# A change to a kernel

A Trainium2 kernel in Tile. Each change is traced through the code before it is run; then its result is given, and at the end why.

## The inputs

From the reference program:

~~~python
D_MODEL = 1024
BATCH = 1
SEQ = 512
DEPTH = 2
CHUNK = 64
Q_BLOCK = 128
HEAD_DIM = 128
N_MIX_HEADS = D_MODEL // HEAD_DIM
MIX_WIDTH = N_MIX_HEADS * HEAD_DIM
A_HEADS = N_MIX_HEADS // 2
B_HEADS = N_MIX_HEADS - A_HEADS
C_HEADS = N_MIX_HEADS // 2
D_HEADS = N_MIX_HEADS - C_HEADS
A_HALF = HEAD_DIM // 2
A_W = A_HEADS * HEAD_DIM
B_W = B_HEADS * HEAD_DIM
C_W = C_HEADS * HEAD_DIM
D_W = D_HEADS * HEAD_DIM
CONV_W = 4
ROPE_THETA = 10000.0
RMS_EPS = 1e-6
PLE_DIM = 256
N_GROUPS = 4
EXPERTS_PER_GROUP = 4
N_EXPERTS = N_GROUPS * EXPERTS_PER_GROUP
TOP_K_IN_GROUP = 2
EXPERT_FF = D_MODEL // 2
EVEN_SPLITS = (A_W, A_W, A_W, B_W, B_W, B_W, B_W, B_HEADS, B_HEADS)
ODD_SPLITS = (C_W, C_W, C_W, C_W, C_HEADS, C_HEADS, D_W, D_W, D_W, D_HEADS)
EVEN_IN = sum(EVEN_SPLITS)
ODD_IN = sum(ODD_SPLITS)
kernel_name = 'hybrid_chunk_causal_trunk'
_first_inputs = setup_inputs
_narrow_inputs = setup_inputs
~~~

The reference program's inputs, by name, type and shape:

~~~text
x: float32 [1, 512, 1024]
p: float32 [2, 1, 512, 256]
norm_mix: float32 [2, 1024]
norm_ffn: float32 [2, 1024]
norm_final: float32 [1024]
ab_w_in: float32 [1, 1024, 3592]
ab_w_out: float32 [1, 1024, 1024]
a_lam_q1: float32 [1, 64]
a_lam_k1: float32 [1, 64]
a_lam_q2: float32 [1, 64]
a_lam_k2: float32 [1, 64]
a_subln: float32 [1, 128]
b_conv: float32 [1, 4, 1024]
b_igate_bias: float32 [1, 4]
b_fgate_bias: float32 [1, 4]
b_norm: float32 [1, 128]
cd_w_in: float32 [1, 1024, 3596]
cd_w_out: float32 [1, 1024, 1024]
c_conv: float32 [1, 4, 1536]
c_a_log: float32 [1, 4]
c_dt_bias: float32 [1, 4]
c_norm: float32 [1, 128]
d_fgate_bias: float32 [1, 4]
moe_w_group: float32 [2, 1024, 4]
moe_b_group: float32 [2, 4]
moe_w_router: float32 [2, 1024, 16]
moe_b_router: float32 [2, 16]
moe_w_gate: float32 [2, 16, 1024, 512]
moe_w_up: float32 [2, 16, 1024, 512]
moe_w_down: float32 [2, 16, 512, 1024]
ple_w_gate: float32 [2, 1024, 1024]
ple_w_proj: float32 [2, 256, 1024]
~~~

## The kernel

This version passes the check below. Parts that the changes do not touch are left out, as marked.

~~~python
import math
from contextlib import ExitStack
import concourse.bass as bass
import concourse.tile as tile
from concourse import mybir
from concourse._compat import with_exitstack
F32 = mybir.dt.float32
F32R = mybir.dt.float32r
BF = mybir.dt.bfloat16
I32 = mybir.dt.int32
AF = mybir.ActivationFunctionType
OP = mybir.AluOpType
AX = mybir.AxisListType
S = 512
DM = 1024
T = 4
KD = 8
NH = 4
HD = 128
NE = 16
FF = 512
EPS = 1e-6
NEG = -1e30
NX = 7
C_ID, C_IOTA, C_I16, C_E128, C_ONE, C_PIDX, C_GLOB = 0, 128, 256, 272, 288, 289, 296
C_MT, C_CH, C_LT, C_SEL, C_LOAD = 296, 424, 552, 680, 392
C_MN, C_COS, C_SIN, C_EVEN = 688, 1200, 1712, 1536
C_BAND, C_MP, C_MS, C_ODD, C_END = 2224, 3120, 3248, 1152, 3376
P_SUB, P_BN, P_CN, P_CB, P_CC, P_GE, P_GO, P_RB, P_END = 0, 1, 2, 3, 35, 83, 86, 89, 91
LAST = 0
EARLY, AFTER = 4, 2
RINGS = (1, 1, 1, 1, 0, 0, 0, 2, 2, 2, 3, 2, 2)
HB, XB, YB, SB = 2, 2, 2, 2
RAW, SPLIT, LOW, MORE = 3, 4, 4, 5
AHEAD = (1, 1)
PRE = 2
RB = {"v": 4, "w": 8, "c0": 10, "c1": 10}
PB = {"m": 4, "w": 4}
ODD_ORDER = ["C0", "C1", "V", "D0", "C2", "D1", "C3", ("C0", "C1"), "D2", ("D0", "C2"), "D3", ("D1", "C3"), ("D2", "D3")]
EVEN_OUT = [(0, 1, 2, 3), (4, 5, 6, 7)]
def _head(name):
    return int(name[1]) + (NH if name[0] == "D" else 0)
def _outs(heads):
    return [("out", nh, heads[i], heads[i + 1]) for nh in range(2) for i in range(0, len(heads), 2)]
def _layer_units(layer):
    if layer == 0:
        u = [("T", 2, k) for k in range(4)] + [("gates", 0)]
        for n in range(NH):
# ... lines 49 to 52 left out
        for heads in EVEN_OUT:
            u += _outs(heads)
    else:
        u = [("gates", 1)]
        for o in ODD_ORDER:
            if o == "V":
                u += [("T", 8, k) for k in range(4)]
            elif isinstance(o, tuple):
                u += _outs([_head(n) for n in o])
            else:
                u += [("F", i, int(o[1])) for i in ((0, 1, 2, 3) if o[0] == "C" else (6, 7))]
    if len(u) % 2:
        u += [("pad",)]
    for e in range(NE + 1):
        u += [(m, e, k) if e < NE else ("pad",) for m in ("gate", "up") for k in range(4)]
        u += [("down", e - 1, k) if e else ("pad",) for k in range(4)]
    u += [("p", layer), ("pp", 0), ("pp", 1)]
    for nh in range(2):
        u += [("pg", nh, k) for k in range(4)]
    return u + [("pad",)]
UNITS = _layer_units(0) + _layer_units(1)
PADS = [0]
for c in range(len(UNITS) // 2):
    PADS.append(PADS[-1] + (UNITS[2 * c] == UNITS[2 * c + 1] == ("pad",)))
FIRST = [[i for i, u in enumerate(UNITS) if u == ("gate", 0, 0)][l] // 2 for l in range(2)]
@with_exitstack
def tile_hybrid_trunk(ctx, tc, x, wst, gains, small, lam, rwt, cst, out, stop=None):
    nc = tc.nc
    def pool_(name, bufs, **k):
        return tc.tile_pool(name=name, bufs=bufs, reuse_waits="tile", **k)
    const = ctx.enter_context(pool_("const", 1))
    st = ctx.enter_context(pool_("st", 2))
    dram = ctx.enter_context(tc.tile_pool(name="dram", bufs=1, space=bass.MemoryType.DRAM))
    mm = nc.tensor.matmul
# ... lines 87 to 91 left out
    h = const.tile([128, T, DM], F32, name="h")
    sm = const.tile([128, P_END], F32, name="sm")
    cs = const.tile([128, C_GLOB], F32, name="cs")
    ident = cs[:, C_ID:C_ID + 128]
    iota = cs[:, C_IOTA:C_IOTA + 128]
    epsc = const.tile([128, 1], F32, name="epsc")
    nc.vector.memset(epsc, EPS)
    onesb = const.tile([128, 128], BF, name="onesb")
    nc.vector.memset(onesb, 1.0)
    identb = const.tile([128, 128], BF, name="identb")
    maskc = const.tile([128, 128], BF, name="maskc")
    maskq = const.tile([128, 128], BF, name="maskq")
    ltri = const.tile([128, 128], BF, name="ltri")
    sel = const.tile([36, NH], F32R, name="sel")
    class W:
# ... lines 107 to 110 left out
        next = 0
        loaded = {}
        more = None
        rings = None
        base = 0
    rawp = ctx.enter_context(pool_("rawp", RAW))
    wp = ctx.enter_context(pool_("wp", SPLIT))
    gp = ctx.enter_context(pool_("gp", 1))
    xt = [None, None]
    def transposed(cx):
        xtp = cx.enter_context(pool_("xt", 1))
        xt[:] = [xtp.tile([128, KD, S], F32R, name="xt" + i) for i in "hl"]
    def banks(cx, **n):
        W.psum = cx.enter_context(pool_("psum", 1, space=bass.MemoryType.PSUM))
        W.banks = n
        W.ring = "w"
    def pm(shape):
        return W.psum.tile(shape, F32, name="m", bufs=W.banks["m"])
    def pw(shape):
        n = W.ring if W.ring in W.banks else "w"
        return W.psum.tile(shape, F32, name=n, bufs=W.banks[n])
    def gain_bc(i, eng=None):
        g = gp.tile([128, DM], F32, name="gbc")
        (eng or nc.sync).dma_start(out=g, in_=gains[i:i + 1, :].to_broadcast([128, DM]))
        return g
    def load(src, eng=None, pool=None, c=None):
        ring = pool or rawp
        if W.rings and not pool:
            ring = W.rings[RINGS[(c - W.base - PADS[c]) % len(RINGS)]]
        r = ring.tile([128, 2, 1024], F32, name="raw")
        (eng or nc.sync).dma_start(out=r, in_=src)
        return r
    def split(src, a=None):
        hi = wp.tile([128, 1024], F32R, name="whi")
        nc.scalar.copy(hi, src)
        lo = wp.tile([128, 1024], F32R, name="wlo")
        nc.vector.tensor_sub(lo, src, hi.bitcast(F32))
        if a:
            return (hi.rearrange("p (a b) -> p a b", a=a), lo.rearrange("p (a b) -> p a b", a=a))
        return hi, lo
    def ahead(eng=None, pool=None):
        c = W.next
        if 2 * c >= len(UNITS):
            return
        W.loaded[c] = load(wst[c], eng, pool, c)
        W.next += 1
    def load_x(t):
        nc.sync.dma_start(out=h[:, t, :], in_=x[t * 128:(t + 1) * 128, :])
    load_x(0)
    nc.sync.dma_start(out=cs, in_=cst[:, :C_GLOB])
    gain = gain_bc(0)
    ahead()
    for t in range(1, T):
        load_x(t)
    nc.sync.dma_start(out=sm, in_=small)
    nc.vector.tensor_copy(identb, ident)
    def unit(kind, a=None):
        while UNITS[W.pos][0] == "pad":
            W.pos += 1
        assert UNITS[W.pos][0] == kind, (UNITS[W.pos], kind)
        c, half = divmod(W.pos, 2)
        if c not in W.loaded:
            W.next = c
            ahead()
        W.pos += 1
        return split(W.loaded[c][:, half, :], a)
    def mm3(ps, l, r, start, stop):
        mm(ps, l[0], r[0], start=start, stop=False)
        mm(ps, l[0], r[1], start=False, stop=False)
        mm(ps, l[1], r[0], start=False, stop=stop)
    def norm_tile(t, gbc, xn):
        ss = st.tile([128, 2], F32, name="nss", bufs=4)
        act(xn, h[:, t, :], AF.Square, accum_out=ss[:, 0:1])
        act(ss[:, 1:2], ss[:, 0:1], AF.Ln, bias=epsc, scale=1.0 / DM)
        act(ss[:, 0:1], ss[:, 1:2], AF.Exp, scale=-0.5)
        stt(xn, h[:, t, :], ss[:, 0:1], gbc, op0=OP.mult, op1=OP.mult)
        return xn
    def to_T(src, t):
        for half in range(2):
            ps = pw([128, 4, 128])
            for d in range(4):
                k = 4 * half + d
                nc.tensor.transpose(ps[:, d, :], src[:, k * 128:(k + 1) * 128], ident)
            o = (slice(None), slice(4 * half, 4 * half + 4), slice(t * 128, (t + 1) * 128))
            nc.scalar.copy(xt[0][o], ps)
            last = nc.vector.tensor_sub(xt[1][o], ps, xt[0][o].bitcast(F32))
        return last
    def proj_f(w, parts=1):
        ps = pm([128, S])
        for i in range(parts):
            c = slice(i * S // parts, (i + 1) * S // parts)
            for k in range(KD):
                mm3(ps[:, c], (w[0][:, k, :], w[1][:, k, :]), (xt[0][:, k, c], xt[1][:, k, c]), k == 0, k == KD - 1)
        return ps
    def proj_t(emit):
        ps = [pm([128, 512]) for _ in range(T)]
        for i in range(4):
            w = unit("T", 2)
            for t in range(T):
                c = slice(t * 128, (t + 1) * 128)
                for j in range(2):
                    k = 2 * i + j
                    mm3(ps[t], (xt[0][:, k, c], xt[1][:, k, c]), (w[0][:, j, :], w[1][:, j, :]), k == 0, k == 7)
        for t in range(T):
            emit(t, ps[t])
    def values(v):
        def emit(t, ps):
            for n in range(NH):
                nc.scalar.copy(v[n][:, t, :HD], ps[:, n * 128:(n + 1) * 128])
        proj_t(emit)
    def conv_silu(tmp, ps, wcol, o, scale=1.0):
        acc = tmp()
        act(acc, ps, AF.Copy, scale=sm[:, wcol + 3:wcol + 4])
        for j in range(1, 4):
            stt(acc[:, j:], ps[:, :S - j], sm[:, wcol + 3 - j:wcol + 4 - j], acc[:, j:], op0=OP.mult, op1=OP.add)
        e = tmp()
        nc.gpsimd.tensor_scalar(e, acc, -80.0, None, op0=OP.max)
        act(e, e, AF.Exp, scale=-1.0)
        act(e, e, AF.Ln, bias=1.0)
        act(e, e, AF.Exp, scale=-1.0)
        stt(o, acc, scale, e, op0=OP.mult, op1=OP.mult)
    def rows_split(r, rows):
        nc.vector.memset(r.bitcast(F32), 0.0)
        nc.scalar.copy(r[0:4, :], rows)
        nc.vector.tensor_sub(r[32:36, :], rows, r[0:4, :].bitcast(F32))
    def bcast(rows, n):
        ps = pw([128, S])
        mm(ps, sel[:, n:n + 1].to_broadcast([36, 128]), rows, start=True, stop=True)
        return ps
    def log_sigmoid_rows(r4, ps, r0, bias):
        f, a = r4(), r4()
        ts(f, ps[r0:r0 + 4, :], bias, None, op0=OP.add)
        ts(a, f, -1.0, None, op0=OP.mult)
        tt(a, a, f, op=OP.max)
        act(a, a, AF.Exp, scale=-1.0)
        act(a, a, AF.Ln, bias=1.0)
        stt(f, f, 0.0, a, op0=OP.min, op1=OP.subtract)
        return f, a
    def cols_of(c, rows):
        ps = pw([128, T, NH])
        for t in range(T):
            nc.tensor.transpose(ps[:, t, :], rows[:, t * 128:(t + 1) * 128], ident[:4, :4])
        nc.vector.tensor_copy(c, ps)
    def mean_ln(tmp, src, scale):
        sq = tmp()
        act(sq, src, AF.Square)
        ps = pw([128, S])
        mm(ps, cs[:, C_ONE:C_ONE + 1].to_broadcast([128, 128]), sq, start=True, stop=True)
        l = tmp()
        act(l, ps, AF.Ln, bias=epsc, scale=scale)
        return l
    def out_proj(mix):
        m = len(mix)
        for nh in range(2):
            w = [unit("out", 2) for _ in range(m // 2)]
            for t in range(T):
                c = slice(t * 128, (t + 1) * 128)
                ps = pm([128, 512])
                for j in range(m):
                    x_, w_ = mix[j], w[j // 2]
                    mm3(ps, (x_[0][:, c], x_[1][:, c]), (w_[0][:, j % 2, :], w_[1][:, j % 2, :]), j == 0, j == m - 1)
                r = slice(nh * 512, (nh + 1) * 512)
                tt(h[:, t, r], h[:, t, r], ps, op=OP.add)
    def softmax_block(p, ps, n):
        nm = st.tile([128, 4], F32, name="nm", bufs=6)
        nc.vector.reduce_max(nm[:, 0:1], ps[:, :n], axis=AX.X)
        ts(nm[:, 1:2], nm[:, 0:1], -1.0, None, op0=OP.mult)
        act(p[:, :n], ps[:, :n], AF.Exp, bias=nm[:, 1:2], accum_out=nm[:, 2:3])
        nc.vector.reciprocal(nm[:, 3:4], nm[:, 2:3])
        return p, nm[:, 3:4]
    def put_T(wt, p, i):
        ps = pw([128, 4, 128])
        for j in range(i + 1):
            nc.tensor.transpose(ps[:, j, :], p[:, j * 128:(j + 1) * 128], ident)
        nc.scalar.copy(wt[:, :i + 1, i * 128:(i + 1) * 128], ps[:, :i + 1, :])
    def put_Tj(wt, p, i):
        ps = pw([128, 4, 128])
        for j in range(i + 1):
            nc.tensor.transpose(ps[:, j, :], p[:, j * 128:(j + 1) * 128], ident)
        for j in range(i + 1):
            nc.scalar.copy(wt[j][:, i * 128:(i + 1) * 128], ps[:, j, :])
    def pv(v, wt):
        o = pw([128, S])
        for j in range(T):
            w = wt[j] if isinstance(wt, list) else wt[:, j]
            mm(o[:, j * 128:], v[:, j, :HD], w[:, j * 128:], start=(j == 0), stop=(j == T - 1))
        return o
    yrow = dram.tile([(NE + NX) * 128, DM], F32, name="yrow")
    xrow = dram.tile([S, DM], F32, name="xrow")
    def norm_T(xn, g):
        for t in range(T):
            last = to_T(norm_tile(t, g, xn()), t)
        return last
    def masks(pool):
        c2 = pool.tile([128, C_LOAD], F32, name="c2", bufs=1)
        nc.sync.dma_start(out=c2, in_=cst[:, C_MT:C_MT + C_LOAD])
        nc.vector.tensor_copy(maskq, c2[:, 0:128])
        nc.vector.tensor_copy(maskc, c2[:, 128:256])
        nc.vector.tensor_copy(ltri, c2[:, 256:384])
        nc.vector.tensor_copy(sel, c2[:36, 384:384 + NH])
    def finish(pool, src, bufs=7):
        hi = pool.tile([128, S], F32R, name="mixh", bufs=bufs)
        lo = pool.tile([128, S], F32R, name="mixl", bufs=bufs)
        nc.scalar.copy(hi, src)
        nc.vector.tensor_sub(lo, src, hi.bitcast(F32))
        return hi, lo
    banks(ctx, m=4, w=4)
    def even_mixer():
        with ExitStack() as cx:
            transposed(cx)
            with pool_("np", 4) as np_:
                turned = norm_T(lambda: np_.tile([128, DM], F32, name="xn"), gain)
# ... lines 323 to 325 left out
            tmp = lambda: mp.tile([128, S], F32, name="tmp", bufs=8)
            ce = mp.tile([128, C_EVEN], F32, name="ce", bufs=1)
# ... lines 328 to 331 left out
            acol = mp.tile([128, T, NH], F32, name="acol", bufs=1)
            ecol = mp.tile([128, T, NH], F32, name="ecol", bufs=1)
            mrs = mp.tile([36, S], F32R, name="mrs", bufs=1)
            lmb = st.tile([128, 4], F32, name="lmb", bufs=1)
            sgain = st.tile([128, 1], F32, name="sgain", bufs=1)
            nlam = lmb[:, 2:3]
            lm = mp.tile([128, 4, 64], F32, name="lm", bufs=1)
            nc.sync.dma_start(out=lm, in_=lam[None].to_broadcast([128, 4, 64]))
            lmt = mp.tile([128, 2, 64], F32, name="lmt", bufs=1)
# ... lines 341 to 348 left out
            va = [mp.tile([128, T, HD + 1], F32, name="v", bufs=6) for _ in range(NH)]
# ... lines 350 to 372 left out
            def rotated():
                qk = mp.tile([128, 2, S], F32, name="qk")
                for i in range(2):
                    ps = proj_f(unit("F", 8))
                    act(qk[:, i, :], ps, AF.Copy, scale=0.125 if i == 0 else 1.0)
                sw = mp.tile([128, 2, S], F32, name="sw", bufs=1)
                for q in range(4):
                    nc.gpsimd.dma_start(out=sw[q * 32:(q + 1) * 32], in_=qk[(q ^ 1) * 32:(q ^ 1) * 32 + 32])
                nc.gpsimd.tensor_tensor(sw, sw, sinb, op=OP.mult)
                tt(qk, qk, cosb, op=OP.mult)
                tt(qk, qk, sw, op=OP.add)
                return qk
            qkn = rotated()
            for n in range(NH):
# ... lines 387 to 389 left out
                wt = mp.tile([128, 4, S], F32, name="wt", bufs=1)
                def logits(i):
                    nk = 128 * (i + 1)
                    pr = []
                    for m in range(2):
                        ps = pw([128, S])
                        r = slice(64 * m, 64 * m + 64)
                        mm(ps[:, :nk], qk[r, 0, i * 128:(i + 1) * 128], qk[r, 1, :nk], start=True, stop=False)
                        mm(ps[:, nk - 128:nk], identb, maskc, start=False, stop=True)
                        pr.append(softmax_block(tmp(), ps, nk))
                    return pr
                nxt = logits(0)
                for i in range(T):
# ... lines 403 to 406 left out
                    c1 = st.tile([128, 1], F32, name="c1", bufs=4)
# ... lines 408 to 416 left out
            vb = [mp.tile([128, T, HD + 1], F32, name="v", bufs=6) for _ in range(NH)]
# ... lines 418 to 420 left out
            og = mp.tile([128, T, 512], F32, name="og", bufs=1)
# ... lines 422 to 426 left out
            def convolved(n):
                qk = mp.tile([128, 2, S], F32, name="qk")
                q, k = qk[:, 0, :], qk[:, 1, :]
                conv_silu(tmp, proj_f(unit("F", 8)), P_CB + 4 * n, q)
                conv_silu(tmp, proj_f(unit("F", 8)), P_CB + 4 * (NH + n), k, HD ** -0.5)
                return q, k
            nxt = convolved(0)
            for n in range(NH):
# ... lines 435 to 440 left out
                at = mp.tile([128, 4, S], F32, name="wt", bufs=1)
# ... lines 442 to 453 left out
                dn = st.tile([128, 2, T], F32, name="dn")
# ... lines 455 to 474 left out
                hi = xp.tile([128, S], F32R, name="mixh", bufs=7)
                lo = xp.tile([128, S], F32R, name="mixl", bufs=7)
# ... lines 477 to 481 left out
    def odd_mixer():
        with ExitStack() as cx:
            xp = cx.enter_context(pool_("xp", 2))
            mp = cx.enter_context(pool_("mp", 2))
            tmp = lambda: mp.tile([128, S], F32, name=W.ring, bufs=RB[W.ring])
            co = mp.tile([128, C_ODD], F32, name="co", bufs=1)
# ... lines 488 to 494 left out
            bcol = mp.tile([128, T, NH], F32, name="bcol", bufs=1)
            betc = mp.tile([128, T, NH], F32, name="betc", bufs=1)
            ktc = mp.tile([128, T, NH], F32, name="ktc", bufs=1)
            brs = mp.tile([36, S], F32R, name="brs", bufs=1)
            crs = mp.tile([36, S], F32R, name="crs", bufs=1)
# ... lines 500 to 502 left out
            ea = st.tile([4, 1], F32, name="ea", bufs=1)
# ... lines 504 to 528 left out
            def mixer_c(o_, n):
# ... lines 530 to 541 left out
                dc = st.tile([128, 2, T], F32, name="dc")
# ... lines 543 to 584 left out
                for i in range(1, 7):
# ... lines 586 to 589 left out
                    if i < 6:
                        ps = pw([128, T, 128])
                        for c in range(T):
                            mm(ps[:, c, :], blk(tv, c), blk(xs, c), start=True, stop=True)
                        tt(q3(ti), q3(ti), ps, op=OP.add)
                        ps = pw([128, T, 128])
                        for c in range(T):
                            nc.tensor.transpose(ps[:, c, :], blk(ti, c), ident)
                        nc.scalar.copy(q3(tv), ps)
                    else:
                        ps = pw([128, T, 128])
                        for c in range(T):
                            mm(ps[:, c, :], blk(xs, c), blk(tv, c), start=True, stop=True)
                        tt(q3(tv), q3(tv), ps, op=OP.add)
                u, w, tb = tmp(), tmp(), tmp()
                tt(q3(tb), q3(tv), col(betc[:, :, n]), op=OP.mult)
                ps = pw([128, T, 128])
                for c in range(T):
                    mm(ps[:, c, :], blk(tb, c), blk(vt, c), start=True, stop=True)
                nc.scalar.copy(q3(u), ps)
                tt(q3(tv), q3(tv), col(ktc[:, :, n]), op=OP.mult)
                ps = pw([128, T, 128])
                for c in range(T):
                    mm(ps[:, c, :], blk(kt, c), blk(tv, c), start=True, stop=True)
                nc.scalar.copy(q3(w), ps)
                kd = tmp()
                tt(q3(kd), q3(kt), col(dc[:, 1, :]), op=OP.mult)
                o = pw([128, T, 128])
                sn = None
                for c in range(T):
                    if c:
                        ps = pw([128, 128])
                        mm(ps, blk(w, c), sn, start=True, stop=True)
                        tt(blk(u, c), blk(u, c), ps, op=OP.subtract)
                        mm(o[:, c, :], sn, blk(qd, c), start=True, stop=False)
                    mm(o[:, c, :], blk(u, c), blk(gt, c), start=(c == 0), stop=True)
                    if c < T - 1:
                        ps = pw([128, 128])
                        mm(ps, blk(kd, c), blk(u, c), start=True, stop=True)
                        s2 = mp.tile([128, 128], F32, name="state")
                        if c:
                            stt(s2, sn, dc[:, 0, c:c + 1], ps, op0=OP.mult, op1=OP.add)
                        else:
                            nc.vector.tensor_copy(s2, ps)
                        sn = s2
# ... lines 635 to 645 left out
            def mixer_d(o_, n, vd):
                q, k = tmp(), tmp()
                act(q, proj_f(unit("F", 8)), AF.Copy, scale=HD ** -0.5)
                nc.scalar.copy(k, proj_f(unit("F", 8)))
                wt = [tmp() for _ in range(T)]
                def logits(i):
                    nk = 128 * (i + 1)
                    ps = pw([128, S])
                    mm(ps[:, :nk], q[:, i * 128:nk], k[:, :nk], start=True, stop=False)
                    mm(ps[:, :nk], sel[:, n:n + 1].to_broadcast([36, 128]), crs[:, :nk], start=False, stop=False)
                    mm(ps[:, nk - 128:nk], identb, maskq, start=False, stop=True)
                    return ps
                ps = logits(0)
# ... lines 659 to 668 left out
            for o in ODD_ORDER:
# ... lines 670 to 673 left out
                elif isinstance(o, tuple):
                    out_proj([mix.pop(n) for n in o])
                elif o[0] == "C":
                    mixer_c(o, int(o[1]))
                else:
                    mixer_d(o, int(o[1]), vd)
    def moe(cx, low, layer):
        raw = gp.tile([128, KD, 20], F32, name="rw")
        nc.gpsimd.dma_start(out=raw, in_=rwt[layer])
        lowp = low.enter_context(pool_("low", LOW))
        late = low.enter_context(pool_("late", 1))
        kp_ = cx.enter_context(pool_("kp", 1, side="right"))
        W.more = cx.enter_context(pool_("more", MORE, side="right"))
        kx = low.enter_context(pool_("kx", 1, side="right"))
        cw = kp_.tile([128, 2, T], F32, name="cw")
        rowi = kp_.tile([128, 2, T], I32, name="rowi")
        exi = kp_.tile([1, 8], I32, name="exi")
        exf = kp_.tile([1, 8], F32, name="exf")
        toki = kp_.tile([128, NE], I32, name="toki")
        tokx = kp_.tile([128, NX], F32, name="tokx")
        tokn = kp_.tile([128, 1], I32, name="tokn")
        cnt = kp_.tile([128, 1], F32, name="cnt")
        slot = kp_.tile([128, 2, T], F32, name="slot")
        wx = kp_.tile([128, 2, 2, T, NX], BF, name="wx")
        W.rings = rawp, lowp, W.more, late
        W.base = FIRST[layer] - PADS[FIRST[layer]]
        stock = [c for c in range(FIRST[layer], FIRST[layer] + len(RINGS) + 6) if UNITS[2 * c] != ("pad",)][:len(RINGS)]
        def fetch(cs_, eng):
            for c in cs_:
                W.loaded[c] = load(wst[c], eng, c=c)
        fetch(stock[:EARLY], nc.gpsimd)
        eh = kx.tile([128, 2, KD, 128], F32R, name="eh")
        el = kx.tile([128, 2, KD, 128], F32R, name="el")
        def split_x(e, src):
            for half in range(2):
                ps = pw([128, 4, 128])
                for d in range(4):
                    k = 4 * half + d
                    nc.tensor.transpose(ps[:, d, :], src[:, k * 128:(k + 1) * 128], ident)
                o = (slice(None), e % 2, slice(4 * half, 4 * half + 4))
                W.turned = nc.scalar.copy(eh[o], ps)
                nc.vector.tensor_sub(el[o], ps, eh[o].bitcast(F32))
        def xpart(e, k):
            return eh[:, e % 2, k, :], el[:, e % 2, k, :]
        def gather(idx):
            xg = kx.tile([128, DM], F32, name="xg", bufs=XB)
            ins = nc.gpsimd.indirect_dma_start(out=xg, out_offset=None, in_=xrow,
                                               in_offset=bass.IndirectOffsetOnAxis(ap=idx, axis=0))
            return xg, ins
        def tokens(at, w, n, wh):
            tp = pw([128, n])
            tt(wh, iota[:, None, None, :].to_broadcast([128, 2, T, 128]),
               at[:, :, :, None].to_broadcast([128, 2, T, 128]), op=OP.is_equal)
            for t in range(T):
                for j in range(2):
                    for m in range(2):
                        mm(tp, wh[:, j, t, :], w[:, j, m, t, :], start=(t + j + m == 0), stop=(t == T - 1 and j + m == 2))
            return tp
        with ExitStack() as rx:
            ra = ExitStack()
            rp = ra.enter_context(pool_("ra", 1))
            fetch(stock[EARLY:len(RINGS) - AFTER], nc.sync)
            rw = rp.tile([128, KD, 40], F32R, name="rws")
            nc.scalar.copy(rw[:, :, 0:20], raw)
            nc.vector.tensor_sub(rw[:, :, 20:40], raw, rw[:, :, 0:20].bitcast(F32))
            g = gain_bc(2 * layer + 1)
            xns = []
            for i in range(2):
                pair = W.more.tile([128, 2, 1024], F32, name="raw")
                for t in range(2):
                    xns.append(norm_tile(2 * i + t, g, pair[:, t, :]))
            lp = pm([128, T, 40])
            rps = pm([40, S])
            rl = rp.tile([40, S], F32, name="rl")
            for i in range(2):
                for t in range(2):
                    nc.gpsimd.dma_start(out=xrow[(2 * i + t) * 128:(2 * i + t + 1) * 128, :], in_=xns[2 * i + t])
                    split_x(t, xns[2 * i + t])
                c = slice(i * 256, (i + 1) * 256)
                for k in range(KD):
                    for j in ((0, 1) if k == 0 else (1, 0)):
                        n = 20 if j else 40
                        mm(rps[:n, c], rw[:, k, :n], (eh, el)[j][:, :, k, :], start=(k == j == 0), stop=(k == KD - 1 and j == 0))
                ts(rl[:, c], rps[:, c], sm[:40, P_RB + layer:P_RB + layer + 1], None, op0=OP.add)
            fetch(stock[len(RINGS) - AFTER:len(RINGS) - LAST], nc.sync)
            for t in range(T):
                nc.tensor.transpose(lp[:, t, :], rl[:, t * 128:(t + 1) * 128], ident[:40, :40])
            ra.close()
            rp = rx.enter_context(pool_("ro", 1))
            lg = rp.tile([128, T, 20], F32, name="lg")
            nc.vector.tensor_copy(lg, lp[:, :, 0:20])
            tt(lg, lg, lp[:, :, 20:40], op=OP.add)
            i4 = cs[:, C_I16:C_I16 + 4][:, None, :]
            def first_max(v, n, name, one):
                m = rp.tile([128, n], F32, name=name + "m")
                nc.vector.reduce_max(m, v, axis=AX.X)
                b = lambda a: a[:, :, None].to_broadcast([128, n, 4])
                ii = i4.to_broadcast([128, n, 4])
                o = rp.tile([128, n, 4], F32, name=name + "o")
                tt(o, v, b(m), op=OP.is_equal)
                tt(o, o, ii, op=OP.mult)
                f = rp.tile([128, n], F32, name=name + "f")
                nc.vector.tensor_reduce(f, o, axis=AX.X, op=OP.min)
                tt(one, ii, b(f), op=OP.is_equal)
                return m
            oa = rp.tile([128, T, 5, 4], F32, name="oa")
# ... lines 780 to 782 left out
            ev = rp.tile([128, T, 4, 4], F32, name="ev")
            o2 = rp.tile([128, T, 4, 4], F32, name="o2")
# ... lines 785 to 788 left out
            ob = rp.tile([128, T, NE], BF, name="ob")
            ob4 = ob.rearrange("p t (g e) -> p t g e", g=4)
            os_ = rp.tile([128, T, 4, 4], F32, name="os")
            tt(os_, oa[:, :, 1:5, :], o2, op=OP.add)
            tt(ob4, os_, gb, op=OP.mult)
            o12 = rp.tile([128, 2, T, NE], F32, name="o12")
            for j, o in enumerate((oa[:, :, 1:5, :], o2)):
                tt(o12[:, j].rearrange("p t (g e) -> p t g e", g=4), o, gb, op=OP.mult)
            pp = pw([128, T + 1, NE])
            for t in range(T):
                for j in range(t):
                    mm(pp[:, t, :], onesb, ob[:, j, :], start=(j == 0), stop=False)
                mm(pp[:, t, :], ltri, ob[:, t, :], start=(t == 0), stop=True)
            for j in range(T):
                mm(pp[:, T, :], onesb, ob[:, j, :], start=(j == 0), stop=(j == T - 1))
            wb = rp.tile([128, 2, 2, T, NE], BF, name="wb")
            t128 = cs[:, C_E128:C_E128 + T][:, :, None]
# ... lines 806 to 809 left out
            om = rp.tile([128, 2, T, NE], F32, name="om", bufs=3)
            pos = rp.tile([128, 2, T], F32, name="pos")
            tt(om, o12, bj(pp[:, :T, :]), op=OP.mult)
            nc.vector.reduce_sum(pos, om, axis=AX.X)
            listed = nc.vector.tensor_copy(toki, tokens(pos, wb, NE, rp.tile([128, 2, T, 128], BF, name="wh")))
            (xg0, _), (xg1, second) = [gather(toki[:, e:e + 1]) for e in range(2)]
            xg = [xg0, xg1]
            with tc.issue_after(second.ins):
                fetch(stock[len(RINGS) - LAST:], nc.gpsimd)
            with tc.issue_after(W.turned.ins), tc.issue_after(listed.ins):
                pre = [unit("gate", 2) for _ in range(SPLIT)]
            split_x(0, xg0)
            tot = rp.tile([128, NE], F32, name="tot")
            nc.vector.tensor_copy(tot, pp[:, T, :])
            ext = rp.tile([128, 2, NE], F32, name="ext")
            ts(ext[:, 0, :], tot, 128.0, None, op0=OP.is_gt)
# ... lines 826 to 829 left out
            xe = rp.tile([1, 8, NE], F32, name="xe")
# ... lines 831 to 836 left out
            rb = rp.tile([128, NE], F32, name="rb")
            tt(rb, ext[:, 1, :], ext[:, 0, :], op=OP.subtract)
            ts(rb, rb, 128.0, -128.0, op0=OP.mult, op1=OP.add)
            sums = rp.tile([128, 2, 2, T], F32, name="sums")
            for i, a in enumerate((e128, rb)):
                om = rp.tile([128, 2, T, NE], F32, name="om", bufs=3)
                tt(om, o12, a[:, None, None, :].to_broadcast([128, 2, T, NE]), op=OP.mult)
                nc.vector.reduce_sum(sums[:, i], om, axis=AX.X)
            over = rp.tile([128, 2, T], F32, name="over")
            xloc = rp.tile([128, 2, T], F32, name="xloc")
            rowf = rp.tile([128, 2, T], F32, name="rowf")
# ... lines 848 to 851 left out
            tt(rowf, rowf, sums[:, 0], op=OP.add)
            nc.vector.tensor_copy(rowi, rowf)
            ts(xloc, over, 65536.0, -65536.0, op0=OP.mult, op1=OP.add)
            tt(xloc, xloc, sums[:, 1], op=OP.add)
            eqx = rp.tile([128, 2, T, NX], F32, name="eqx")
# ... lines 857 to 859 left out
            ge = rp.tile([128, 2, T, NX], F32, name="ge")
# ... lines 861 to 869 left out
            pt = rp.tile([128, T, 4], F32, name="pt")
            m12 = rp.tile([128, 2, T], F32, name="m12")
# ... lines 872 to 876 left out
            ptop = rp.tile([128, T], F32, name="ptop")
            nc.vector.reduce_sum(ptop, pt, axis=AX.X)
            nc.vector.reciprocal(ptop, ptop)
            ee = rp.tile([128, T], F32, name="ee")
            tt(ee, m12[:, 1], m12[:, 0], op=OP.subtract)
            act(ee, ee, AF.Exp)
            er = rp.tile([128, T], F32, name="er")
            ts(er, ee, 1.0, None, op0=OP.add)
            nc.vector.reciprocal(er, er)
            tt(cw[:, 0, :], er, ptop, op=OP.mult)
            tt(cw[:, 1, :], cw[:, 0, :], ee, op=OP.mult)
        with pool_("wk", 2) as wk:
            def swiglu(g, u):
                s = wk.tile([128, FF], F32, name="sg", bufs=SB)
                ts(s, g, -80.0, None, op0=OP.max)
                act(s, s, AF.Exp, scale=-1.0)
                act(s, s, AF.Ln, bias=1.0)
                act(s, s, AF.Exp, scale=-1.0)
                tt(s, s, g, op=OP.mult)
                tt(s, s, u, op=OP.mult)
                ps = pw([128, 4, 128])
                for f in range(4):
                    nc.tensor.transpose(ps[:, f, :], s[:, f * 128:(f + 1) * 128], ident)
                return ps
            def split_h(ps):
                hh = wk.tile([128, 4, 128], F32R, name="hh", bufs=HB)
                hl = wk.tile([128, 4, 128], F32R, name="hl", bufs=HB)
                nc.scalar.copy(hh, ps)
                nc.vector.tensor_sub(hl, ps, hh.bitcast(F32))
                return hh, hl
            hs = None
            for e in range(NE + 1):
                if e < NE:
                    if e + 2 < NE:
                        xg.append(gather(toki[:, e + 2:e + 3])[0])
                    gu = []
                    for m in ("gate", "up"):
                        ps = pm([128, FF])
                        for kp in range(4):
                            w = pre.pop(0) if pre else unit(m, 2)
                            for j in range(2):
                                k = 2 * kp + j
                                mm3(ps, xpart(e, k), (w[0][:, j, :], w[1][:, j, :]), k == 0, k == 7)
                        gu.append(ps)
                        if m == "gate" and e + 1 < NE:
                            split_x(e + 1, xg[e + 1])
                    if e == 0:
                        wh = wk.tile([128, FF], F32, name="sg", bufs=SB).bitcast(BF)
                        wh = wh.rearrange("p (a t b) -> p a t b", a=2, t=T)
                        nc.vector.tensor_copy(tokx, tokens(slot, wx, NX, wh))
                        nc.vector.tensor_copy(tokn, tokx[:, 0:1])
                        nc.vector.memset(cnt, 1.0)
                    with tc.high_priority(offset=40):
                        hh, hl = split_h(swiglu(*gu))
                last, hs = hs, (hh, hl)
                if e:
                    yp = [pm([128, 512]) for _ in range(2)]
                    for f in range(4):
                        w = unit("down")
                        for nh in range(2):
                            r = slice(nh * 512, (nh + 1) * 512)
                            mm3(yp[nh], (last[0][:, f, :], last[1][:, f, :]), (w[0][:, r], w[1][:, r]), f == 0, f == 3)
                    y = wk.tile([128, DM], F32, name="y", bufs=YB)
                    for nh in range(2):
                        nc.scalar.copy(y[:, nh * 512:(nh + 1) * 512], yp[nh])
                    put = nc.scalar.dma_start(out=yrow[(e - 1) * 128:e * 128, :], in_=y)
            ahead(pool=rawp)
            ahead(pool=W.more)
            pj = [W.more.tile([128, 2, 1024], F32, name="raw") for _ in range(2)]
            with tc.issue_after(put.ins):
                for _ in range(PRE):
                    ahead(nc.scalar, W.more)
            pe_ = unit("p", 2)
            w = [unit("pp", 2) for _ in range(2)]
            for t in range(T):
                c = slice(t * 128, (t + 1) * 128)
                for nh in range(2):
                    ps = pm([128, 512])
                    for j in range(2):
                        mm3(ps, (pe_[0][:, j, c], pe_[1][:, j, c]), (w[nh][0][:, j, :], w[nh][1][:, j, :]), j == 0, j == 1)
                    nc.scalar.copy(pj[t // 2][:, t % 2, nh * 512:(nh + 1) * 512], ps)
            with tc.issue_after(put.ins):
                nx = nc.values_load(exi[0:1, NX:NX + 1], min_val=0, max_val=NX,
                                    skip_runtime_bounds_check_because="1024 places fill at most 7 further blocks")
            with tc.If(nx > 0):
                with tc.For_i(0, nx, 1) as xi:
                    ex = nc.sync.value_load(exi[0:1, bass.ds(xi, 1)], min_val=0, max_val=NE - 1)
                    xgx, _ = gather(tokn)
                    eq = wk.tile([128, NX], F32, name="eq", bufs=1)
                    ef = wk.tile([128, 1], F32, name="ef", bufs=1)
                    stt(eq, cs[:, C_IOTA:C_IOTA + NX], cnt, tokx, op0=OP.is_equal, op1=OP.mult)
                    nc.vector.reduce_sum(ef, eq, axis=AX.X)
                    nc.vector.tensor_copy(tokn, ef)
                    ts(cnt, cnt, 1.0, None, op0=OP.add)
                    src = lambda c: wst[bass.ds(ex * 6 + (FIRST[layer] + c), 1)].rearrange("o p a b -> (o p) a b")
                    raw = {}
                    def part(c, i, a=None):
                        if c not in raw:
                            raw[c] = load(src(c), pool=rawp)
                        return split(raw[c][:, i, :], a)
                    split_x(0, xgx)
                    gu = []
                    for m in range(2):
                        ps = pm([128, FF])
                        for kp in range(4):
                            w = part(2 * m + kp // 2, kp % 2, 2)
                            for j in range(2):
                                k = 2 * kp + j
                                mm3(ps, xpart(0, k), (w[0][:, j, :], w[1][:, j, :]), k == 0, k == 7)
                        gu.append(ps)
                    hh, hl = split_h(swiglu(*gu))
                    yp = [pm([128, 512]) for _ in range(2)]
                    for f in range(4):
                        w = part(10 + f // 2, f % 2)
                        for nh in range(2):
                            r = slice(nh * 512, (nh + 1) * 512)
                            mm3(yp[nh], (hh[:, f, :], hl[:, f, :]), (w[0][:, r], w[1][:, r]), f == 0, f == 3)
                    y = wk.tile([128, DM], F32, name="y", bufs=YB)
                    for nh in range(2):
                        nc.scalar.copy(y[:, nh * 512:(nh + 1) * 512], yp[nh])
                    nc.sync.dma_start(out=yrow[bass.ds(xi * 128 + NE * 128, 128), :], in_=y)
        W.more = W.rings = None
        return cw, rowi, pj
    def ple(cx, layer, cw, rowi, pj):
        mp = cx.enter_context(pool_("pl", 1))
        for t in range(T):
            for j in range(2):
                yg = mp.tile([128, DM], F32, name="yg", bufs=5)
                last = nc.gpsimd.indirect_dma_start(
                    out=yg, out_offset=None, in_=yrow,
                    in_offset=bass.IndirectOffsetOnAxis(ap=rowi[:, j, t:t + 1], axis=0))
                stt(h[:, t, :], yg, cw[:, j, t:t + 1], h[:, t, :], op0=OP.mult, op1=OP.add)
            to_T(h[:, t, :], t)
        with tc.issue_after(last.ins):
            for _ in range(AHEAD[layer]):
                ahead(nc.gpsimd)
        for nh in range(2):
            w = [unit("pg", 2) for _ in range(4)]
            for t in range(T):
                ps = pm([128, 512])
                c = slice(t * 128, (t + 1) * 128)
                for k in range(KD):
                    wk = w[k // 2]
                    mm3(ps, (xt[0][:, k, c], xt[1][:, k, c]), (wk[0][:, k % 2, :], wk[1][:, k % 2, :]), k == 0, k == 7)
                s = mp.tile([128, 512], F32, name="sg", bufs=3)
                r = slice(nh * 512, (nh + 1) * 512)
                ts(s, ps, -80.0, None, op0=OP.max)
                act(s, s, AF.Exp, scale=-1.0)
                act(s, s, AF.Ln, bias=1.0)
                act(s, s, AF.Exp, scale=-1.0)
                tt(s, s, pj[t // 2][:, t % 2, r], op=OP.mult)
                tt(h[:, t, r], h[:, t, r], s, op=OP.add)
        with tc.issue_after(last.ins):
            g = gain_bc(2 * layer + 2, nc.gpsimd)
        xn = lambda: mp.tile([128, DM], F32, name="yg", bufs=5)
        if layer:
            for t in range(T):
                nc.sync.dma_start(out=out[t * 128:(t + 1) * 128, :], in_=norm_tile(t, g, xn()))
        else:
            norm_T(xn, g)
    def finish_h():
        for t in range(T):
            nc.sync.dma_start(out=out[t * 128:(t + 1) * 128, :], in_=h[:, t, :])
    def layer(i, cx):
        with ExitStack() as wx:
            with ExitStack() as low:
                r = moe(wx, low, i)
            transposed(cx)
            ple(wx, i, *r)
    even_mixer()
    if stop == "mix0":
        return finish_h()
    with ExitStack() as cx:
        layer(0, cx)
        if stop == "ple0":
            return finish_h()
        odd_mixer()
    if stop == "mix1":
        return finish_h()
    with ExitStack() as cx:
        layer(1, cx)
def _constants():
    import numpy as np
    c = np.zeros((128, C_END), np.float32)
    p = np.arange(128)[:, None]
# ... lines 1062 to 1087 left out
def _pack(i):
    import numpy as np
    f = {k: np.asarray(v) for k, v in i.items()}
    widths = {0: (512,) * 7 + (4, 4), 1: (512,) * 4 + (4, 4) + (512,) * 3 + (4,)}
    units = []
    for layer in range(2):
        w = f["ab_w_in"][0] if layer == 0 else f["cd_w_in"][0]
        wo = f["ab_w_out"][0] if layer == 0 else f["cd_w_out"][0]
        offs = np.concatenate([[0], np.cumsum(widths[layer])])
        kmaj = lambda a: a.reshape(a.shape[0] // 128, 128, a.shape[1]).transpose(1, 0, 2)
        for u in _layer_units(layer):
            o = np.zeros((128, 1024), np.float32)
            kind = u[0]
            if kind == "gates":
                g = np.zeros((DM, 128), np.float32)
                parts = [7, 8] if layer == 0 else [4, 5, 9]
                for j, s in enumerate(parts):
                    g[:, 32 * j:32 * j + 4] = w[:, offs[s]:offs[s] + 4]
                o = kmaj(g)
            elif kind == "T":
                o = kmaj(w[u[2] * 256:(u[2] + 1) * 256, offs[u[1]]:offs[u[1]] + 512])
            elif kind == "F":
# ... lines 1110 to 1148 left out
_NAMES = ["x", "wst", "gains", "small", "lam", "rwt", "cst"]
def kernel(**inputs):
# ... lines 1151 to 1158 left out
    for name in _NAMES:
        a = _np.ascontiguousarray(packed[name])
        arrays[f"in_{name}_dram"] = a
        args.append(nc.dram_tensor(f"in_{name}_dram", a.shape, _mybir.dt.from_np(a.dtype), kind="ExternalInput").ap())
    args.append(nc.dram_tensor("out_0_dram", (S, DM), F32, kind="ExternalOutput").ap())
# ... lines 1164 to 1168 left out
~~~

## The check

Each version is built for the chip and then run in the instruction-level simulator with its race detector on. The run must end, and the outputs must be finite and agree with the reference within bounds. A version can fail by a data race, a semaphore race, a deadlock, NaN or inf, wrong values, a read of memory that it has not written, or a refusal by the build. The simulator fills memory that was never written with NaN and refuses most reads of bytes that still belong to an earlier tile. Tile gives a tile its slot at its first write; tiles of one tag take their slots in the order in which the code first writes them, while other ready work may be reordered; a deadlock over slots is found when the kernel is built.

## Change 1, to the kernel above

~~~diff
--- before.py
+++ after.py
@@ -34,6 +34,8 @@
 RAW, SPLIT, LOW, MORE = 3, 4, 4, 5
 AHEAD = (1, 1)
 PRE = 2
+EG = 4
+DOWN = [(f, nh) for f in range(4) for nh in range(2)], [(f, nh) for nh in range(2) for f in range(4)]
 RB = {"v": 4, "w": 8, "c0": 10, "c1": 10}
 PB = {"m": 4, "w": 4}
 ODD_ORDER = ["C0", "C1", "V", "D0", "C2", "D1", "C3", ("C0", "C1"), "D2", ("D0", "C2"), "D3", ("D1", "C3"), ("D2", "D3")]
@@ -140,10 +142,10 @@
         r = ring.tile([128, 2, 1024], F32, name="raw")
         (eng or nc.sync).dma_start(out=r, in_=src)
         return r
-    def split(src, a=None):
-        hi = wp.tile([128, 1024], F32R, name="whi")
+    def split(src, a=None, pool=None):
+        hi = (pool or wp).tile([128, 1024], F32R, name="whi")
         nc.scalar.copy(hi, src)
-        lo = wp.tile([128, 1024], F32R, name="wlo")
+        lo = (pool or wp).tile([128, 1024], F32R, name="wlo")
         nc.vector.tensor_sub(lo, src, hi.bitcast(F32))
         if a:
             return (hi.rearrange("p (a b) -> p a b", a=a), lo.rearrange("p (a b) -> p a b", a=a))
@@ -164,7 +166,7 @@
         load_x(t)
     nc.sync.dma_start(out=sm, in_=small)
     nc.vector.tensor_copy(identb, ident)
-    def unit(kind, a=None):
+    def unit(kind, a=None, pool=None):
         while UNITS[W.pos][0] == "pad":
             W.pos += 1
         assert UNITS[W.pos][0] == kind, (UNITS[W.pos], kind)
@@ -173,7 +175,7 @@
             W.next = c
             ahead()
         W.pos += 1
-        return split(W.loaded[c][:, half, :], a)
+        return split(W.loaded[c][:, half, :], a, pool)
     def mm3(ps, l, r, start, stop):
         mm(ps, l[0], r[0], start=start, stop=False)
         mm(ps, l[0], r[1], start=False, stop=False)
@@ -684,7 +686,8 @@
         late = low.enter_context(pool_("late", 1))
         kp_ = cx.enter_context(pool_("kp", 1, side="right"))
         W.more = cx.enter_context(pool_("more", MORE, side="right"))
-        kx = low.enter_context(pool_("kx", 1, side="right"))
+        kc = cx.enter_context(ExitStack())
+        kx = kc.enter_context(pool_("kx", 1, side="right"))
         cw = kp_.tile([128, 2, T], F32, name="cw")
         rowi = kp_.tile([128, 2, T], I32, name="rowi")
         exi = kp_.tile([1, 8], I32, name="exi")
@@ -885,7 +888,8 @@
             nc.vector.reciprocal(er, er)
             tt(cw[:, 0, :], er, ptop, op=OP.mult)
             tt(cw[:, 1, :], cw[:, 0, :], ee, op=OP.mult)
-        with pool_("wk", 2) as wk:
+        if True:
+            wk = kc.enter_context(pool_("wk", 2, side="right"))
             def swiglu(g, u):
                 s = wk.tile([128, FF], F32, name="sg", bufs=SB)
                 ts(s, g, -80.0, None, op0=OP.max)
@@ -931,26 +935,37 @@
                 last, hs = hs, (hh, hl)
                 if e:
                     yp = [pm([128, 512]) for _ in range(2)]
-                    for f in range(4):
-                        w = unit("down")
-                        for nh in range(2):
-                            r = slice(nh * 512, (nh + 1) * 512)
-                            mm3(yp[nh], (last[0][:, f, :], last[1][:, f, :]), (w[0][:, r], w[1][:, r]), f == 0, f == 3)
+                    w = {}
+                    for f, nh in DOWN[e == NE]:
+                        if f not in w:
+                            w[f] = unit("down")
+                        r = slice(nh * 512, (nh + 1) * 512)
+                        mm3(yp[nh], (last[0][:, f, :], last[1][:, f, :]), (w[f][0][:, r], w[f][1][:, r]), f == 0, f == 3)
                     y = wk.tile([128, DM], F32, name="y", bufs=YB)
                     for nh in range(2):
-                        nc.scalar.copy(y[:, nh * 512:(nh + 1) * 512], yp[nh])
-                    put = nc.scalar.dma_start(out=yrow[(e - 1) * 128:e * 128, :], in_=y)
+                        r = slice(nh * 512, (nh + 1) * 512)
+                        nc.scalar.copy(y[:, r], yp[nh])
+                        if e == NE:
+                            put = nc.scalar.dma_start(out=yrow[(e - 1) * 128:e * 128, r], in_=y[:, r])
+                    if e < NE:
+                        nc.scalar.dma_start(out=yrow[(e - 1) * 128:e * 128, :], in_=y)
+            low.close()
+            pq = ExitStack()
+            wq = pq.enter_context(pool_("wq", 3))
             ahead(pool=rawp)
             ahead(pool=W.more)
             pj = [W.more.tile([128, 2, 1024], F32, name="raw") for _ in range(2)]
             with tc.issue_after(put.ins):
                 for _ in range(PRE):
                     ahead(nc.scalar, W.more)
-            pe_ = unit("p", 2)
-            w = [unit("pp", 2) for _ in range(2)]
-            for t in range(T):
-                c = slice(t * 128, (t + 1) * 128)
-                for nh in range(2):
+            pe_ = unit("p", 2, wq)
+            w = [unit("pp", 2, wq)]
+            with tc.issue_after(put.ins):
+                w.append(unit("pp", 2, wq))
+            pg = [unit("pg", 2) for _ in range(EG)]
+            for nh in range(2):
+                for t in range(T):
+                    c = slice(t * 128, (t + 1) * 128)
                     ps = pm([128, 512])
                     for j in range(2):
                         mm3(ps, (pe_[0][:, j, c], pe_[1][:, j, c]), (w[nh][0][:, j, :], w[nh][1][:, j, :]), j == 0, j == 1)
@@ -973,7 +988,7 @@
                     def part(c, i, a=None):
                         if c not in raw:
                             raw[c] = load(src(c), pool=rawp)
-                        return split(raw[c][:, i, :], a)
+                        return split(raw[c][:, i, :], a, wq)
                     split_x(0, xgx)
                     gu = []
                     for m in range(2):
@@ -995,9 +1010,11 @@
                     for nh in range(2):
                         nc.scalar.copy(y[:, nh * 512:(nh + 1) * 512], yp[nh])
                     nc.sync.dma_start(out=yrow[bass.ds(xi * 128 + NE * 128, 128), :], in_=y)
+        pq.close()
+        kc.close()
         W.more = W.rings = None
-        return cw, rowi, pj
-    def ple(cx, layer, cw, rowi, pj):
+        return cw, rowi, pj, pg
+    def ple(cx, layer, cw, rowi, pj, pg):
         mp = cx.enter_context(pool_("pl", 1))
         for t in range(T):
             for j in range(2):
@@ -1011,7 +1028,7 @@
             for _ in range(AHEAD[layer]):
                 ahead(nc.gpsimd)
         for nh in range(2):
-            w = [unit("pg", 2) for _ in range(4)]
+            w = [pg.pop(0) if pg else unit("pg", 2) for _ in range(4)]
             for t in range(T):
                 ps = pm([128, 512])
                 c = slice(t * 128, (t + 1) * 128)
~~~

### Trace

1. Hunks in order.
- Constants: `EG = 4`; `DOWN`, a pair of eight-entry lists of (f, nh).
- `split`, `unit`: optional `pool`, default `wp`; tags `whi`, `wlo`.
- `kx` moves from `low` to a new stack `kc` inside `cx`, still on the right side.
- `wk` moves from the left side to the right, into `kc`.
- Down loop: order from `DOWN[e == NE]`, splits kept in dict `w`; the last block is stored in two halves, and `put` is set only there.
- `low.close()` is now inside `moe`; new left pool `wq` with 3 bufs.
- `p` and `pp` splits go to `wq`; four `pg` splits are made early; the projection loop has nh outside.
- The overflow loop splits into `wq`; `pq` and `kc` are closed; `pg` is returned.
- `ple` pops `pg` first.

2. Indices of the down loop. `DOWN[False]` is (0,0),(0,1),(1,0)…, the old order. `DOWN[True]` is (0,0),(1,0),(2,0),(3,0),(0,1)…(3,1). For each nh, f runs 0 to 3 in both, so start at f == 0 and stop at f == 3 hold. `yp[0]` and `yp[1]` are two `m` tiles of 2 KiB each, so each accumulation group has its own bank. The Trainium skill's PSUM page says a start flag clears written bits over the whole bank; a second group in the other bank is untouched by that.

3. Slots of `wp` in the last trip, e = 16. Could holding `w[0]`..`w[3]` starve the tag? `SPLIT` is 4. The four splits are made by (0,0)..(3,0); none needs a fifth slot before (0,1) releases `w[0]`. Gate and up are skipped at e = 16, so no other `wp` tile lies among them. Four of four fit. For e = 1..15 each `w[f]` has its last read at (f,1), so a Python reference left in the dict keeps nothing: releases follow accesses.

4. The half stores. `nc.scalar.copy(y[:, r], yp[nh])` writes 512 columns, and the DMA takes `y[:, r]` to `yrow[1920:2048, r]`. The copy for nh = 1 writes the other columns while the first DMA reads, so the bytes are disjoint. Readers of `yrow` are the gathers in `ple`, and Tile records dependencies on both writers. Is `put` always bound before use? `e == NE` with nh = 0 and 1 occurs in every call, and the later binding, nh = 1, stays.

5. Closing `low` early: does `W.rings` still reach a closed pool? `W.rings` holds `lowp` and `late` until `W.more = W.rings = None`. A call of `ahead()` with no pool would take one of them. The tail units after e = 16 are p, pp0, pp1, eight pg, pad. Each e contributes 12 units, so with `gate 0 0` on a chunk start the tail chunks are A=(p,pp0), B=(pp1,pg0), C=(pg1,pg2), D=(pg3,pg4), E=(pg5,pg6), F=(pg7,pad). The last down chunk was loaded on demand, leaving `W.next` at A. Then `ahead(pool=rawp)` loads A, `ahead(pool=W.more)` loads B, and the two `PRE` calls load C and D. The early units are p, pp0 (A), pp1, pg0 (B), pg1, pg2 (C), pg3 (D). All are in `W.loaded`, so no call without a pool is made. The overflow loop passes `pool=rawp`. E and F are loaded in `ple`, after the rings are None, into `rawp`.

6. `W.more` slots: B, C, D, `pj[0]`, `pj[1]` make five, and `MORE` is 5. Loads B, C, D write first; the `pj` copies follow. D's second half (pg4) is read in `ple`; `W.more` belongs to `cx`, which is `wx` in `layer` and still open.

7. `wp` across the overflow loop: the four `pg` splits hold all four slots until the first nh of `ple`. Who else asks for a slot in between? `part` is now `split(raw[c][:, i, :], a, wq)`. `split_x`, `swiglu` and `split_h` use `kx` and `wk`. Inside `ple`, `to_T` uses `xt` and PSUM. In nh = 0, `pg.pop(0)` runs four times; in nh = 1 `pg` is empty and `unit` takes slots released by nh = 0's matmuls. This is where a deadlock would have arisen, and the `wq` argument removes it.

8. `wq` has 3 bufs: pe_, w[0], w[1] are three. They die with the projection loop. In the loop each part is split, multiplied and dropped, so three slots rotate.

9. Stack order of pools. Left at that point: …, `gp`, `lowp`, `late`; `ra` and `ro` are closed. `low.close()` pops `late`, then `lowp`, both on top, since `wk` is now on the right. `wq` goes on top and is popped by `pq.close()`. Right: `kp`, `more`, `kx`, `wk`; `kc.close()` pops `wk`, then `kx`. `cx` later closes an empty `kc`, and `layer`'s closing of `low` finds it empty. `transposed(cx)` and `pl` then go on the left as before.

10. Space. In the expert phase the same pools are open together as before: `lowp`, `late`, `kx`, `wk`, with the same tags. The sum is unchanged; only the side differs. Afterwards 24 KiB of `wq` replaces the 40 KiB of `lowp` and `late`. No growth at the peak.

11. Bytes reused: `wq` lies where `lowp` raws lay, perhaps with down weights not yet split. Its first writers are the copies of `unit("p", 2, wq)`; they wait for releases of the older tiles, whose readers are earlier splits that depend on nothing later. `wk` on the right may overlap `ro` tiles; their last readers need no `wk` tile either. No cycle forms. The readers of `wq` and `wk` come after their own writes.

12. `issue_after(put.ins)` around the second pp split: the edge binds the scalar copy after `put`. `put` needs `y` and the down matmuls, which come before it. The C and D loads sit behind `put` on the same queue, and the `pg` copies wait on them; the chain runs one way. The vector `tensor_sub` depends on the copy.

13. Projection order: nh outside, t inside writes every `pj[t // 2][:, t % 2, …]` quarter once, 8 blocks in all, with `c` still set from t. Operands have the shapes and types of before: f32r SBUF inputs, f32 PSUM.

14. The left-out lines (parts of `_layer_units`, setup) affect layer 0's parity only through the printed `if len(u) % 2` pad. The riskiest access is the early `pg` splits that live over the dynamic loop; `return split(raw[c][:, i, :], a, wq)` closes it, and the four preloaded chunks close the use of the closed rings. No fault was found; the forecast is a pass, with remaining doubt on the builder's handling of a pool closed in mid-phase.

Verdict before the run: it passes the check (chance of passing: 84 in 100).

### Result

The version passed the check.

## Why change 1 passed

A near version deadlocked:

~~~text
DeadlockException: Deadlock detected!
Tile whi_5623 (needed by I-5574, BassTileConditionalBlock from kernel.py::977) is waiting for a slot of tag 'whi' (without tag= or offset=, a tile's tag is its name) of pool 'wp' (bufs=4); all of that tag's slots are held by whi_5486, whi_5490, whi_5494, whi_5498.
If the tiles on a line above must be live at the same time, raise bufs= for their tag or give some of them another tag.
  line 1181, in kernel: with _tile.TileContext(nc) as tc:
~~~

From that version to this one:

~~~diff
--- before.py
+++ after.py
@@ -971,5 +971,4 @@
                         mm3(ps, (pe_[0][:, j, c], pe_[1][:, j, c]), (w[nh][0][:, j, :], w[nh][1][:, j, :]), j == 0, j == 1)
                     nc.scalar.copy(pj[t // 2][:, t % 2, nh * 512:(nh + 1) * 512], ps)
-            pq.close()
             with tc.issue_after(put.ins):
                 nx = nc.values_load(exi[0:1, NX:NX + 1], min_val=0, max_val=NX,
@@ -990,5 +989,5 @@
                         if c not in raw:
                             raw[c] = load(src(c), pool=rawp)
-                        return split(raw[c][:, i, :], a)
+                        return split(raw[c][:, i, :], a, wq)
                     split_x(0, xgx)
                     gu = []
@@ -1012,4 +1011,5 @@
                         nc.scalar.copy(y[:, nh * 512:(nh + 1) * 512], yp[nh])
                     nc.sync.dma_start(out=yrow[bass.ds(xi * 128 + NE * 128, 128), :], in_=y)
+        pq.close()
         kc.close()
         W.more = W.rings = None
~~~

The riskiest place is `pg = [unit("pg", 2) for _ in range(EG)]`. With `EG = 4` and `SPLIT` 4 it takes every `whi` and `wlo` slot of `wp`. Their readers are the matmuls of the first `nh` trip in `ple`, after `with tc.If(nx > 0):`. Any split from `wp` inside that block must wait for slots that only later code frees.

The near version did this: it closed `pq` before the block and called `split(raw[c][:, i, :], a)`, so parts came from `wp`. The message says a `whi` tile needed by `I-5574`, a `BassTileConditionalBlock`, waits while four tiles hold all the slots. Those four are likely the early `pg` splits; the message gives only tile ids. An If block is scheduled as one unit, and it cannot be put after those readers: they use `xt`, which `ple` makes from `h` after its gathers of `yrow`, and the block writes `yrow`.

Here `return split(raw[c][:, i, :], a, wq)` and the late `pq.close()` give the loop three slots of its own per tag. `pe_` and the two `pp` splits, their earlier holders, are last read before the block. The deciding rule, that a tile waits for a free slot of its tag, comes from the message.

On a chip. No chip run of this version is shown, and a pass in the simulator leaves that open.

The trace in hindsight. The forecast was right. Step 7 decided it: four `pg` splits hold `wp`, and the `wq` argument keeps the overflow loop away from them. Step 8 completes it by counting three slots that are free again by then. Step 12 has one false count: "the pg copies wait on them", of the C and D loads. By step 5's own chunk table the first `pg` unit lies in B, loaded by `ahead(pool=W.more)` on the sync queue, so three of the four copies wait on C or D. The one-way chain still holds. Step 5 overstates one risk: A to D are the 97th to 100th chunks that are not pads, so `RINGS` would send a load of them with no pool to `rawp` or `W.more`, not to `lowp` or `late`. Step 11 gives the overlap of `wk` with `ro` only as a possibility. The pass settles the doubt over closing `low` and `pq` in mid-phase for this build.

To carry over. When splits or loads are moved early and held across a conditional block, count the slots of their tag in their pool that remain: if none is left until after the block, no tile of that tag can be made from that pool inside it.
